# A change to a kernel

A Trainium2 kernel in raw Bass. Each change is traced through the code before it is run; then its result is given, and at the end why.

## The inputs

From the reference program:

~~~python
D_MODEL = 1024
BATCH = 1
SEQ = 256
DEPTH = 2
HEAD_DIM = 64
HG_HEADS = 4
HG_WIDTH = HG_HEADS * HEAD_DIM
HG_CHUNK = 64
ATT_HEADS = 8
ATT_KV_HEADS = 2
ATT_WIDTH = ATT_HEADS * HEAD_DIM
ATT_KV_WIDTH = ATT_KV_HEADS * HEAD_DIM
WINDOW = 128
ROPE_THETA = 10000.0
SG_GROUPS = 4
SG_WIDTH = SG_GROUPS * HEAD_DIM
SG_CHUNK = 128
MIX_WIDTH = HG_WIDTH + ATT_WIDTH + SG_WIDTH
IN_SPLITS = (HG_WIDTH, HG_WIDTH, HG_WIDTH, HG_WIDTH,
             ATT_WIDTH, ATT_KV_WIDTH, ATT_KV_WIDTH,
             SG_WIDTH, SG_WIDTH)
IN_WIDTH = sum(IN_SPLITS)
D_FF = 2816
PLE_DIM = 256
N_NORMS = 8
EPS = 1e-6
MASK_VALUE = -1e30
LB_FLOOR = 1e-30
N_META = 16
N_A_LAYERS = DEPTH // 2
N_B_LAYERS = DEPTH - N_A_LAYERS
CONV_W = 3
N_HEADS = 8
QK_NOPE_DIM = 128
QK_ROPE_DIM = 64
V_DIM = 128
Q_RANK = 384
KV_RANK = 256
Q_BLOCK = 128
N_GROUPS = 8
EXPERTS_PER_GROUP = 8
N_EXPERTS = N_GROUPS * EXPERTS_PER_GROUP
TOP_K_IN_GROUP = 2
D_EXPERT = 256
EXPERT_BLOCK = 128
NORM_EPS = 1e-6
def setup_inputs(seed=0):
    out = dict(first_inputs(seed))
    for name, value in second_inputs(seed + 1).items():
        if name != "x":
            out[name + "_2"] = value
    return out
def setup_inputs(seed=0):
    import zlib
    import numpy as np
    out = dict(_drawn_inputs(seed))
    spreads = {}
    factors = {'attn_sinks': 4.041,
     'norm_mix_g_2': 3.59,
     'norm_ffn_g_2': 3.805,
     'kv_norm_g_2': 8.0,
     'ckv_norm_g_2': 8.0,
     'cq_norm_g_2': 8.0,
     'final_norm_g_2': 2.827}
    for name, (base, spread) in spreads.items():
        noise = np.random.default_rng([zlib.crc32(name.encode()), seed]).standard_normal(out[name].shape)
        drawn = base * np.exp(spread * noise) if base else spread * noise
        out[name] = __import__('jax').numpy.asarray(drawn.astype(out[name].dtype))
    for name, factor in factors.items():
        out[name] = (out[name] * factor).astype(out[name].dtype)
    return out
~~~

## The kernel

This version passes the check below. Parts that the changes do not touch are left out, as marked.

~~~python
from contextlib import ExitStack
import numpy as np
import concourse.bass as bass
from concourse import mybir
F32 = mybir.dt.float32
I32 = mybir.dt.int32
ALU = mybir.AluOpType
ACT = mybir.ActivationFunctionType
AX = mybir.AxisListType
P = 128
D = 1024
KD = D // P
SEQ = 256
DEPTH = 2
META = 16
# ... lines 16 to 24 left out
LN_FLOOR = float(np.log(np.float32(1e-30)))
NG = 8
NE = 64
BLK = 32
TOPK = 2
GROUP = SLOTS
MAX_BLOCKS = NE + (T2 * TOPK) // BLK
MAX_GROUPS = -(-MAX_BLOCKS // GROUP)
# ... lines 33 to 39 left out
C2 = float(np.float32(TWO_PI - C1))
C3 = float(np.float32(TWO_PI - C1 - np.float64(np.float32(C2))))
ROUND = 1.5 * 2.0 ** 23
LEVELS = [64, 32, 16, 8, 4, 2, 1, 0]
def const_table():
# ... lines 45 to 53 left out
    put("ident", (p == c))
    put("ones", np.ones((P, P)))
# ... lines 56 to 60 left out
    first, parts, first_n, n = parts, [], n, 0
# ... lines 62 to 64 left out
    put("iota", np.broadcast_to(c, (P, P)))
    put("block_starts", np.broadcast_to(BLK * (1 + np.arange(8))[None], (P, 8)))
    put("valid", np.concatenate([np.ones((P, 2)), (p < META)], 1))
    put("fold", (p % 32 == c[:, :META]))
    second, parts, second_n, n = parts, first, n, first_n
# ... lines 70 to 72 left out
    first, parts, first_n, n = parts, second, n, second_n
    pos = [np.arange(P) + META, np.arange(P) + META + P, np.minimum(np.arange(P), META - 1)]
    ang = np.stack([q.astype(np.float32)[:, None] * inv2[None] for q in pos], 1).astype(np.float32)
    put("cos2", np.cos(ang.astype(np.float64)).reshape(P, -1))
    put("sin2", np.sin(ang.astype(np.float64)).reshape(P, -1))
    second, parts, n = parts, first, first_n
# ... lines 79 to 85 left out
    put("levels", np.concatenate(masks, 1))
    put("minus_half", np.full((P, 8), -0.5))
    return np.concatenate(parts, 1), np.concatenate(second, 1), at
CONSTS, CONSTS2, CONST_AT = const_table()
NCONST = CONSTS.shape[1]
NCONST2 = CONSTS2.shape[1]
SECOND = ("causal0", "causal1", "causal2", "iota", "block_starts", "valid", "fold", "cos2", "sin2")
ROWS2 = ["norm_mix_g_2", "norm_ffn_g_2", "kv_norm_g_2", "ckv_norm_g_2", "cq_norm_g_2", "conv_w_2",
         "hgrn_lb_logits"]
def expert_parts(gate, up, down):
    layers, experts = gate.shape[:2]
    gu = np.stack([w.reshape(layers, experts, P, 2, 4, 256) for w in (gate, up)], 5)
    gu = gu.transpose(0, 1, 3, 2, 4, 5, 6).reshape(layers, experts, 2, P, PART)
    dn = down.reshape(layers, experts, 2, P, D).transpose(0, 1, 3, 2, 4).reshape(layers, experts, 1, P, PART)
    return np.ascontiguousarray(np.concatenate([gu, dn], 2))
def w_out_rows(w):
    heads = w[:, 256:768].reshape(DEPTH, 2, 4, HD, D).transpose(0, 2, 1, 3, 4).reshape(DEPTH, 512, D)
    return np.ascontiguousarray(np.concatenate([w[:, 0:256], heads, w[:, 768:1024]], 1))
def row_starts(shapes):
    at, n = {}, 0
    for name in ROWS2:
        at[name] = n
# ... lines 108 to 113 stand in the diff
        self.small_loaded = sem("small_loaded")
        self.h_loaded = sem("h_loaded")
        self.gl_ready = sem("gl_ready")
        self.h_half = sem("h_half")
        self.h_turned = sem("h_turned")
        self.xT_act = sem("xT_act")
        self.xT_vec = sem("xT_vec")
        self.h_sq = sem("h_sq")
        self.diag_ready = sem("diag_ready")
        self.r_done = sem("r_done")
        self.y_done = sem("y_done")
        self.y_sq = sem("y_sq")
        self.gate_scaled = sem("gate_scaled")
        self.rows_loaded = sem("rows_loaded")
        self.pad = sem("pad")
        self.h_upd = sem("h_upd")
# ... lines 130 to 202 left out
class MoeSemaphores:
    def __init__(self, sem):
        self.router_loaded = sem("router_loaded")
        self.pe_step = sem("pe_step")
        self.vec_step = sem("vec_step")
        self.act_step = sem("act_step")
        self.routed = sem("routed")
        self.onehot_ready = sem("onehot_ready")
# ... lines 211 to 215 left out
        self.hidden = sem("hidden")
# ... lines 217 to 221 left out
        self.added = sem("added")
def build(nc, A, out):
    ctx = ExitStack()
    with ctx:
        def sb(name, shape, dt=F32):
            return ctx.enter_context(nc.sbuf_tensor(name, shape, dt))
        S = Semaphores(lambda name: ctx.enter_context(nc.semaphore(name)))
# ... lines 229 to 235 left out
        const = sb("const", [P, NCONST])
# ... lines 237 to 240 left out
        arena = sb("arena", [P, ARENA])
        PS = ctx.enter_context(nc.psum_tensor("PS", [P, 8, 512], F32))
# ... lines 243 to 245 left out
        def cst(name):
            o, n = CONST_AT[name]
            return const2[:, o:o + n] if name in SECOND else const[:, o:o + n]
        ident = cst("ident")
# ... lines 250 to 260 left out
        posi = small[:, 106:108].bitcast(I32)
# ... lines 262 to 277 left out
        def take(at, shape):
            n = int(np.prod(shape))
            assert at + n <= ARENA, (at, shape)
            v = arena[:, at:at + n]
            if len(shape) == 2:
                v = v.rearrange("p (a b) -> p a b", a=shape[0])
            elif len(shape) == 3:
                v = v.rearrange("p (a b c) -> p a b c", a=shape[0], b=shape[1])
            elif len(shape) == 4:
                v = v.rearrange("p (a b c d) -> p a b c d", a=shape[0], b=shape[1], c=shape[2])
            return v
# ... lines 289 to 307 left out
        rprod = arena[:, 11264:12288]
# ... lines 309 to 332 left out
        def cols(name, n, first=0):
            return gT2[:, G2[name] + first:G2[name] + first + n]
        def several(name, n):
            return [[ctx.enter_context(nc.semaphore(f"moe{i}_{name}{j}")) for j in range(n)] for i in range(DEPTH)]
        slot_free = several("slot_free", SLOTS)
        gu_loaded, gu_used = several("gu_loaded", 2), several("gu_used", 2)
        HALF = KD // 2
        M = [MoeSemaphores(lambda name: ctx.enter_context(nc.semaphore(f"moe{i}_{name}"))) for i in range(DEPTH)]
        cb = take(0, [2, 2, T2])
        zp = take(1088, [2, T2 + 2])
        cy = take(1636, [2, T2])
        convT = take(2180, [KD, T2])
        rb3, rb3sq = arena[:, 4400:4400 + T2], arena[:, 4672:4672 + T2]
        diag3 = take(4944, [3, P])
        strips = take(5400, [2, 512])
        wr = take(11400, [KD, NG + NE])
        gk = arena[:, 11976:11984]
        lg2 = take(576, [3, NG + NE])
# ... lines 351 to 367 stand in the diff
        hid2 = arena[:, 5680:5936]
        hidT = take(5936, [2, P])
        ysb = arena[:, 6704:7728]
        weightsT = arena[:, 7728:7728 + T2]
        weights_, weights1 = take(8000, [3, P]), take(8400, [3, P])
        wgt = {i: arena[:, 10800 + 4 * i:10803 + 4 * i] for i in range(2)}
        lat = take(0, [3, KV_RANK + ROPE2 + Q_RANK])
        ckvT = take(2112, [2, T2])
        cqT = take(2656, [3, T2])
        krT = arena[:, 3472:3472 + T2]
        qrT = take(3744, [NH2 // 2, T2])
        val = take(4832, [3, NH2 * P])
        qr = take(7904, [3, NH2 * ROPE2])
        qro = take(9440, [3, NH2 * ROPE2])
        kro = take(10976, [3, 2, ROPE2])
        knT, qnT = xT2, xT
# ... lines 384 to 388 left out
        def mla_weights(sp, groups):
# ... lines 390 to 392 left out
            for half in range(2):
                sp.wait_ge(gu_used[0][half], groups * GROUP)
# ... lines 395 to 415 left out
        def mla_pe(pe, turn):
# ... lines 417 to 430 left out
            for t in range(3):
                w = META if t == 2 else P
                for bank, c0 in ((3, 0), (4, P), (5, 320), (6, 320 + P), (7, 320 + 2 * P)):
                    nc.tensor.transpose(PS[:, bank, xcol(t)], lat[0:w, t, c0:c0 + P], ident[0:w, 0:w])
                last = nc.tensor.transpose(PS[:, 0, xcol(t)], kro[0:w, t].rearrange("p a b -> p (a b)"), ident[0:w, 0:w])
# ... lines 436 to 469 left out
            for pair in range(NH2 // 2):
                b = bank_of(n)
                for t in range(3):
                    w = META if t == 2 else P
                    last = nc.tensor.transpose(PS[:, b, xcol(t)], qro[0:w, t, pair * P:(pair + 1) * P], ident[0:w, 0:w])
# ... lines 475 to 492 left out
            def outputs(s):
# ... lines 494 to 496 left out
                for i in range(4):
                    for c in pieces:
                        ck = META if c == 2 else P
                        last = nc.tensor.transpose(PS[0:ck, b + i, c * P:c * P + w], prob[s % 2][0:w, i, xcol(c)], ident[0:w, 0:w])
# ... lines 501 to 518 left out
        def mla_act(act):
# ... lines 520 to 567 left out
            act.dma_start(rows[:, 3, :], A["final_norm_g_2"].unsqueeze(0).to_broadcast([P, D])).then_inc(S.final_loaded, 16)
        def mla_vec(dve, rstd, turned):
            v_, settle = nc.vector, dve.drain
            kv_gain = cols("kv_norm_g_2", 8)
            for u, (t, n) in enumerate(((0, 0), (0, 1), (1, 0), (1, 1))):
                dve.wait_ge(S.h2_turned, H2_TURNED[2] + u + 1)
                v_.tensor_tensor(xT2[:, 4 * n:4 * n + 4, xcol(t)], PS[:, 4 + u, :].rearrange("p (k w) -> p k w", w=P),
                                 kv_gain[:, 4 * n:4 * n + 4].unsqueeze(2).to_broadcast([P, 4, P]), ALU.mult).then_inc(S.h2T_vec, 1)
# ... lines 576 to 584 left out
            def rotate(w, ts, x, heads, out, scratch):
                nt = ts.stop - ts.start
                cs, sn = [cst(n).rearrange("p (t d) -> p t d", d=32)[0:w, ts].unsqueeze(2).to_broadcast([w, nt, heads, 32])
# ... lines 588 to 594 left out
                for e, (a, b, op) in enumerate([(pr[0], pr[1], ALU.subtract), (pr[2], pr[3], ALU.add)]):
                    o = out(e)
                    if o.shape[2] != heads:
                        a, b = a.to_broadcast([w, nt, o.shape[2], 32]), b.to_broadcast([w, nt, o.shape[2], 32])
# ... lines 599 to 626 left out
            def masked(s):
# ... lines 628 to 631 left out
                v_.scalar_tensor_tensor(pv, PS[0:w, b:b + 4, 0:nk], (P + ROPE2) ** -0.5,
                                        cst(f"causal{t}")[0:w, 0:nk].unsqueeze(1).to_broadcast([w, 4, nk]), ALU.mult, ALU.add)
                settle()
                v_.tensor_reduce(smax[0:w, b:b + 4], pv, AX.X, ALU.max)
# ... lines 636 to 638 left out
            for s, (t, hf) in enumerate(STEPS):
# ... lines 640 to 645 left out
                v_.tensor_tensor(xn[0:w, t, hf * 512:(hf + 1) * 512].rearrange("p (h e) -> p h e", e=P),
                                 PS[0:w, b, :].rearrange("p (h e) -> p h e", e=P),
                                 srden[0:w, b:b + 4].unsqueeze(2).to_broadcast([w, 4, P]), ALU.mult).then_inc(S.mla_out, 1)
# ... lines 649 to 662 left out
        def experts(sp, i):
# ... lines 664 to 666 left out
            def gate_up(e, j, half):
                part(e, j, half).then_inc(gu_loaded[i][half], 16)
            def down(e, j):
                part(e, j, 2).then_inc(M[i].dn_loaded, 16)
            for half in range(2):
                for j in range(GROUP):
                    if half == 0:
                        sp.wait_ge(slot_free[i][j], 1)
                    gate_up(slice(j, j + 1), j, half)
            for j in range(GROUP):
                down(slice(j, j + 1), j)
            sp.wait_ge(M[i].routed, 1)
            groups = sp.value_load(ng[0:1, 0:1], min_val=NE // GROUP, max_val=MAX_GROUPS)
            with sp.Fori(1, groups) as g:
                es = [sp.value_load(eid[0:1, bass.ds(g * GROUP + j, 1)], min_val=0, max_val=NE - 1) for j in range(GROUP)]
                for half in range(2):
                    sp.wait_ge(gu_used[i][half], g * GROUP)
                    for j in range(GROUP):
                        gate_up(bass.ds(es[j], 1), j, half)
# ... lines 686 to 705 left out
        def h2_square(b, half_at, t, n):
            act = nc.scalar
            if half_at is not None:
# ... lines 709 to 711 left out
        def meta_copied(dve, b, turned_at, bank, outs):
            dve.wait_ge(S.h2_turned, H2_TURNED[b] + turned_at)
            for dst, gain in outs:
                last = nc.vector.tensor_tensor(dst[:, :, 0:META], PS[:, bank, 0:KD * META].rearrange("p (k w) -> p k w", w=META),
                                               gain.unsqueeze(2).to_broadcast([P, KD, META]), ALU.mult)
            last.then_inc(S.h2T_vec, 1)
        def last_quarter(dve, b, turned_at, gain):
            dve.wait_ge(S.h2_turned, H2_TURNED[b] + turned_at)
            nc.vector.tensor_tensor(xT[:, 4:8, xcol(1)], PS[:, 3, :].rearrange("p (k w) -> p k w", w=P),
                                    gain[:, 4:8].unsqueeze(2).to_broadcast([P, 4, P]), ALU.mult).then_inc(S.h2T_vec, 1)
# ... lines 722 to 725 left out
        def h2_turn(b, t, n, bank, half_at):
# ... lines 727 to 729 left out
            if t == 2:
                for k in range(KD):
                    last = pe.transpose(PS[:, bank, k * META:(k + 1) * META], h[0:META, 2, k * P:(k + 1) * P], ident[0:META, 0:META])
            else:
                for k in range(4):
                    last = pe.transpose(PS[:, bank, k * P:(k + 1) * P], h[:, t, (4 * n + k) * P:(4 * n + k + 1) * P], ident)
            last.then_inc(S.h2_turned, 1)
        def out_projection(pe, i, src, slots):
# ... lines 738 to 744 left out
            def logits(t, ks=range(KD)):
                r = META if t == 2 else P
                for k in ks:
                    last = mm(PS[0:r, 4, t * (NG + NE):(t + 1) * (NG + NE)], lhsT=xT[:, k, xcol(t)], rhs=wr[:, k, :],
# ... lines 749 to 767 left out
            for n in range(2):
                last = mm(PS[0:META, 6 + n, :], lhsT=cst("fold"), rhs=strips[:, n, :], start=True, stop=True)
# ... lines 770 to 786 left out
            logits(1, range(4, KD)).then_inc(M[i].pe_step, 1)
# ... lines 788 to 836 left out
        def moe_act(act, i, r):
# ... lines 838 to 846 left out
            act.wait_ge(M[i].vec_step, 1)
            a_.activation(r8[2], r8[1], ACT.Exp).then_inc(M[i].act_step, 1)
            act.wait_ge(M[i].vec_step, 2)
            a_.activation(r1[4], r1[3], ACT.Exp).then_inc(M[i].act_step, 1)
            act.wait_ge(M[i].routed, 1)
            groups = act.value_load(ng[0:1, 0:1], min_val=NE // GROUP, max_val=MAX_GROUPS)
            act.sem_inc(M[i].y_copied, 1)
            with act.Fori(0, groups) as g:
                act.wait_ge(gu_used[i][1], g * GROUP + GROUP)
                act.wait_ge(M[i].hidden, g + 1)
# ... lines 857 to 862 left out
        def second_vec(dve, rstd, turned):
# ... lines 864 to 869 left out
            for t in range(3):
                w = META if t == 2 else P
                last = v_.tensor_scalar(diag3[0:w, t, 0:w], ident[0:w, 0:w], rs[0:w, t:t + 1], None, ALU.mult)
# ... lines 873 to 893 left out
            moe_vec(dve, 0, 29)
            mla_vec(dve, rstd, turned)
            moe_vec(dve, 1, 33)
            for t in range(2):
                dve.wait_ge(S.h2_sq, 5 + t)
                v_.tensor_scalar(ms[:, t:t + 1], ssq[:, 0, t:t + 1], EPS, None, ALU.add).then_inc(S.ms_ready, 1)
            dve.wait_ge(S.final_loaded, 16)
            for t in range(2):
                dve.wait_ge(S.rstd_ready, 35 + t)
                v_.scalar_tensor_tensor(xn[:, t, :], h[:, t, :], rs[:, t:t + 1], rows[:, 3, :], ALU.mult, ALU.mult).then_inc(S.out_ready, 1)
        def moe_vec(dve, i, r):
            v_, settle = nc.vector, dve.drain
            dve.wait_ge(S.const2_loaded, 16)
            dve.wait_ge(M[i].router_loaded, 48)
            out_vec(dve, i, cols("norm_ffn_g_2", 8, 8 * i))
            v_.memset(lg2, 0.0)
# ... lines 910 to 915 stand in the diff
            def first_of(dst, vals, top, cand, least):
                v_.tensor_tensor(cand, vals, b8(top), ALU.is_equal)
                settle()
                v_.scalar_tensor_tensor(cand, cand, -1000.0, iota8, ALU.mult, ALU.add)
                settle()
# ... lines 921 to 926 stand in the diff
                v_.tensor_scalar(lg2[0:w, t, :], PS[0:w, 4, t * (NG + NE):(t + 1) * (NG + NE)], rs[0:w, t:t + 1], None, ALU.mult)
            settle()
            gl8 = lg2[:, :, 0:NG]
            v_.tensor_reduce(r1[0], gl8, AX.X, ALU.max)
            settle()
            v_.tensor_tensor(r8[1], gl8, b8(r1[0]), ALU.subtract).then_inc(M[i].vec_step, 1)
            first_of(r8[3], gl8, r1[0], r8[0], r1[1])
            settle()
            tmp = e1.rearrange("p t (e g) -> p t e g", e=8)
            v_.tensor_tensor(tmp, lg2[:, :, NG:].rearrange("p t (g e) -> p t e g", g=NG),
                             r8[3].unsqueeze(2).to_broadcast([P, 3, 8, 8]), ALU.mult)
            settle()
            v_.tensor_reduce(r8[4], tmp, AX.X, ALU.add)
            settle()
            v_.tensor_reduce(r1[1], r8[4], AX.X, ALU.max)
            settle()
            first_of(r8[5], r8[4], r1[1], r8[0], r1[2])
            settle()
            v_.scalar_tensor_tensor(r8[6], r8[5], -1e30, r8[4], ALU.mult, ALU.add)
            settle()
            v_.tensor_reduce(r1[2], r8[6], AX.X, ALU.max)
            settle()
            v_.tensor_tensor(r1[3], r1[2], r1[1], ALU.subtract).then_inc(M[i].vec_step, 1)
            first_of(r8[7], r8[6], r1[2], r8[0], r1[5])
            v_.tensor_tensor(r8[8], r8[3], b8(cst("valid")), ALU.mult)
            settle()
            for dst, one in ((e1, r8[5]), (e2, r8[7])):
                v_.tensor_tensor(dst.rearrange("p t (g e) -> p t g e", g=NG), r8[8].unsqueeze(3).to_broadcast([P, 3, 8, 8]),
                                 one.unsqueeze(2).to_broadcast([P, 3, 8, 8]), ALU.mult)
            settle()
            v_.tensor_tensor(msel, e1, e2, ALU.add)
            settle()
# ... lines 959 to 964 stand in the diff
            settle()
            v_.tensor_tensor(r1[6], r1[6], r1[7], ALU.mult)
            settle()
# ... lines 968 to 974 stand in the diff
            settle()
# ... lines 976 to 1021 stand in the diff
                    v_.tensor_scalar(weights1[:, t, :], iota, pos[:, 3 + t:4 + t], wgt[1][:, t:t + 1], ALU.is_equal, ALU.mult)
                settle()
                v_.tensor_tensor(weights_, weights_, weights1, ALU.add).then_inc(M[i].weights_ready, 1)
            def add_outputs(g):
                for t in range(3):
# ... lines 1027 to 1049 stand in the diff
                weights()
                settle()
                selection()
                dve.wait_ge(M[i].silu, g + 1)
                v_.tensor_tensor(hid2, sl, PS[:, 2, DE:2 * DE], ALU.mult).then_inc(M[i].hidden, 1)
                add_outputs(g)
                gathered(g + 1)
            for t, banks in ((0, 6), (1, 0), (2, 2))[0:3 - i]:
                dve.wait_ge(M[i].combined, 3 * groups + t + 1)
                if i == 0 and t < 2:
                    for n in range(2):
                        c = slice(512 * n, 512 * n + 512)
                        v_.tensor_tensor(h[:, t, c], h[:, t, c], PS[:, banks + n, :], ALU.add).then_inc(S.h2_half, 1)
                else:
                    w = META if t == 2 else P
                    v_.tensor_tensor(tile2(h[0:w, t, :]), tile2(h[0:w, t, :]), PS[0:w, banks:banks + 2, :],
                                     ALU.add).then_inc(S.h2_half, 1)
        def second_pe(pe, turn, loaded, dense):
# ... lines 1068 to 1074 left out
            for x in range(KD):
# ... lines 1076 to 1081 left out
                for s in range(3):
# ... lines 1083 to 1085 left out
                    if x == 0 and s == 1:
                        pe.wait_ge(S.diag_ready, 3 * DEPTH + 1)
                        for t in range(3):
                            r = META if t == 2 else P
                            spread_ = mm(PS[:, 7, xcol(t)], lhsT=cst("ones")[0:r, :], rhs=diag3[0:r, t, 0:r], start=True, stop=True)
                        spread_.then_inc(S.r_done, 1)
                last.then_inc(S.conv_products, 1)
                if j == 1:
                    pe.drain().then_inc(unit_free[slot] if slot < 2 else slot_free[0][slot], 1)
            for j in range(2):
                loaded(17, j)
            pe.wait_ge(S.conv_ready, KD - 1)
            out_projection(pe, 0, convT, (0, 1))
            moe_pe(pe, 0)
            mla_pe(pe, turn)
            out_projection(pe, 1, xT, (3, 0))
            moe_pe(pe, 1)
        def dense_rows(src, w, bank, t, width, kk, at=0):
            rows_ = META if t == 2 else P
            for k in range(kk):
                last = nc.tensor.matmul(PS[0:rows_, bank, at:at + width], lhsT=src[:, k, xcol(t)], rhs=w[:, k, 0:width],
                                        start=k == 0, stop=k == kk - 1)
# ... lines 1108 to 1121 stand in the diff
                for k in range(HALF * half, HALF * half + HALF):
                    for t in range(3):
                        w = META if t == 2 else P
                        last = mm(PS[:, half, (k % HALF) * P:(k % HALF + 1) * P], lhsT=xn[0:w, t, k * P:(k + 1) * P],
# ... lines 1126 to 1133 stand in the diff
                w = META if t == 2 else P
                if t == 0:
                    pe.wait_ge(M[i].y_copied, n + 1)
                if bank == 6:
                    pe.wait_ge(M[i].added, 3 * n + t + 1)
                for c in range(2):
                    last = mm(PS[0:w, bank + c, :], lhsT=weightsT[:, P * t:P * t + w], rhs=ysb[:, c * 512:(c + 1) * 512],
                              start=True, stop=True)
                last.then_inc(M[i].combined, 1)
            gu = [ring[:, j, 0:2 * PART].rearrange("p (k w) -> p k w", k=KD) for j in range(GROUP)]
            with pe.Fori(0, groups) as g:
                for half in range(2):
                    pe.wait_ge(M[i].xgT_ready, 2 * g + half + 1)
                    pe.wait_ge(gu_loaded[i][half], g * 64 + 64)
                    for k in range(HALF * half, HALF * half + HALF):
                        for j in range(GROUP):
                            last = mm(PS[BLK * j:BLK * (j + 1), 2, :], lhsT=xgT[:, k, j * BLK:(j + 1) * BLK],
                                      rhs=gu[j][:, k, :], start=k == 0, stop=k == KD - 1)
                            if k % HALF == HALF - 1:
                                last.then_inc(gu_used[i][half], 1)
                combine(g, 0)
                select(g + 2, 0)
                combine(g, 1)
                select(g + 2, 1)
                combine(g, 2)
                pe.wait_ge(M[i].hidden, g + 2)
                for f in range(2):
                    last = nc.tensor.transpose(PS[:, 3, f * P:(f + 1) * P], hid2[:, f * P:(f + 1) * P], ident)
                pe.wait_ge(M[i].weights_ready, g + 1)
                for t in range(3):
                    w = META if t == 2 else P
                    last = nc.tensor.transpose(PS[:, 4, P * t:P * t + w], weights_[0:w, t, :], ident[0:w, 0:w])
# ... lines 1166 to 1168 left out
                for n in range(2):
                    for f in range(2):
                        for j in range(GROUP):
                            w = ring[:, j, 4096:6144].rearrange("p (f n) -> p f n", f=2)
                            last = mm(PS[BLK * j:BLK * (j + 1), 4 + n, :], lhsT=hidT[:, f, j * BLK:(j + 1) * BLK],
# ... lines 1174 to 1180 left out
        def _(sp):
# ... lines 1182 to 1191 left out
            sp.dma_start(const[:, :], A["const_table"]).then_inc(S.const_loaded, 16)
# ... lines 1193 to 1245 left out
        def _(pool):
            nc_ = nc.gpsimd
            def rstd(r, n):
                pool.wait_ge(S.ms_ready, r + 1)
                nc_.tensor_tensor(rs[:, 0:n], ms[:, 0:n], cst("minus_half")[:, 0:n], ALU.pow).then_inc(S.rstd_ready, 1)
            pool.wait_ge(S.const_loaded, 16)
            def power(n, dst, src, count):
                pool.wait_ge(S.ms_ready, n + 1)
                nc_.tensor_tensor(dst, src, cst("minus_half")[:, 0:count], ALU.pow).then_inc(S.rstd_ready, 1)
            with pool.Fori(0, DEPTH) as l:
                pool.wait_ge(S.h_upd, 4 * l + 1)
                pool.sem_inc(S.pad, 1)
                n0 = POWS * l
                power(n0, rsh, msh, 2)
                for i in range(4):
                    nc_.dma_start(rows[:, i, :], A["norm_gains"][bass.ds(l, 1), 2 * i + 1, :].to_broadcast([P, D])).then_inc(S.rows_loaded, 16)
# ... lines 1262 to 1264 left out
                nc_.dma_start(lng[:, :], A["sg_ln_gain"][bass.ds(l, 1), :].to_broadcast([P, 256])).then_inc(S.rows_loaded, 16)
                nc_.dma_start(hgn[:, :], A["hgrn_norm_gain"][bass.ds(l, 1), :].to_broadcast([P, HD])).then_inc(S.rows_loaded, 16)
                nc_.dma_start(sinks[:, :], A["attn_sinks"][bass.ds(l, 1), :].to_broadcast([P, 8])).then_inc(S.rows_loaded, 16)
# ... lines 1268 to 1281 left out
        def _(act):
# ... lines 1283 to 1300 left out
            def ffn(m):
                def one(f, b, first=False):
                    act.wait_ge(S.gate_scaled, FT * m + f + 1)
                    if not first:
# ... lines 1305 to 1440 left out
        def _(dve):
            v_ = nc.vector
            settle = dve.drain
            def rstd(r, n, width, sums=None, sq=None):
                dve.wait_ge(S.square_done, (r - POWS * DEPTH + 2 * DEPTH if sq is None else sq) + 1)
                if sums is not None:
                    v_.tensor_reduce(ss[:, 0:n], sums, AX.X, ALU.add)
# ... lines 1448 to 1458 left out
            def post(l, i, n0, factor, src, made=None):
# ... lines 1460 to 1462 left out
                def half(v, u):
                    return v[:, u // 2, 512 * (u % 2):512 * (u % 2) + 512]
                def gained(u):
                    if made is None:
# ... lines 1467 to 1470 left out
                    v_.scalar_tensor_tensor(half(xn, u), src(u), factor, rows[:, i, 512 * (u % 2):512 * (u % 2) + 512],
# ... lines 1472 to 1476 left out
                def updated(t):
                    settle()
                    dve.wait_ge(S.rstd_ready, POWS * l + n0 + t + 1)
                    for u in (2 * t, 2 * t + 1):
                        v_.scalar_tensor_tensor(half(h, u), half(xn, u), rsy[:, t:t + 1], half(h, u),
# ... lines 1482 to 1487 left out
                if made is None:
# ... lines 1489 to 1495 left out
            def h_copied(q, g0):
                dve.wait_ge(S.h_turned, 4 * q + 4)
                v_.tensor_tensor(xT[:, 4:8, xcol(1)], PS[:, 3, :].rearrange("p (k w) -> p k w", w=P),
                                 gl[:, g0 + 4:g0 + 8].unsqueeze(2).to_broadcast([P, 4, P]), ALU.mult).then_inc(S.xT_vec, 1)
# ... lines 1500 to 1503 left out
            def spread(n, bank):
                for t in range(2):
                    last = v_.tensor_scalar(diag[:, t, :], ident, rsh[:, t:t + 1], None, ALU.mult)
# ... lines 1507 to 1510 left out
            def ffn(m):
                def one(f, b, first=False):
# ... lines 1513 to 1517 left out
                    if not first:
# ... lines 1519 to 1525 left out
            def mixer(l):
                rb2 = rb[:, :].unsqueeze(1).to_broadcast([P, 2, 2 * P])
# ... lines 1528 to 1534 left out
                v_.scalar_tensor_tensor(w1, fs, 0.0, w3, ALU.min, ALU.subtract)
                settle()
                v_.tensor_tensor(w2, w1, fs, ALU.subtract)
# ... lines 1538 to 1549 left out
                for c in range(2):
                    v_.tensor_tensor_scan(w1[:, c, :], cst("ones")[:, 0:1].to_broadcast([P, 256]), w5[:, c, :], 0.0,
# ... lines 1552 to 1554 left out
                def distance(i):
# ... lines 1556 to 1558 left out
                    v_.tensor_tensor(dif[:, i % 2].rearrange("p c (n s) -> p (c n) s", s=2 * s), b,
                                     b[:, :, s - 1:s].to_broadcast([P, n, 2 * s]), ALU.subtract).then_inc(S.hgrn_vec, 1)
# ... lines 1561 to 1568 left out
                def gathered(i):
                    settle()
                    dve.wait_ge(S.hgrn_pe, 10 * l + 1 + i)
                    b = 2 * (i % 2)
                    if i == 0:
                        v_.tensor_copy(att10, PS[:, b:b + 2, 0:256].rearrange("p a (c n) -> p a c n", c=2))
                    else:
                        dve.sem_inc(S.pad, 1)
                        m = cst("levels")[:, (i - 1) * P:i * P].bitcast(I32)
                        v_.copy_predicated(att.rearrange("p a b c q -> p (a b c) q"), m.unsqueeze(1).to_broadcast([P, 8, P]),
                                           PS[:, b:b + 2, :].rearrange("p a (c q) -> p (a c) q", q=P))
                def rotated(n, ts, c0, heads, place):
# ... lines 1581 to 1583 left out
                    cs, sn = [tab[:, ts, :].unsqueeze(2).to_broadcast([P, nt, heads, 32]) for tab in (rope_cos, rope_sin)]
# ... lines 1585 to 1589 left out
                    for e, (a, b, op) in enumerate([(pr[0], pr[1], ALU.subtract), (pr[2], pr[3], ALU.add)]):
# ... lines 1591 to 1602 left out
                def scored(i):
# ... lines 1604 to 1607 left out
                    bias = cst("window")[:, P:2 * P] if i == 0 else cst("window")
                    v_.scalar_tensor_tensor(probs[i], PS[:, 5:7, :].rearrange("p a (h k) -> p (a h) k", k=w), HD ** -0.5,
                                            bias.unsqueeze(1).to_broadcast([P, n, w]), ALU.mult, ALU.add)
                    settle()
                    v_.tensor_reduce(top[:, hs], probs[i], AX.X, ALU.max)
# ... lines 1613 to 1616 left out
                    v_.tensor_tensor(sink[:, hs], sinks[:, hs], top[:, hs], ALU.subtract).then_inc(S.scores_ready, 1)
                def scaled(i):
# ... lines 1619 to 1626 left out
                    v_.tensor_tensor(probs[i], probs[i], inv[:, hs].unsqueeze(2).to_broadcast([P, n, w]),
# ... lines 1628 to 1630 left out
                for i in range(8):
# ... lines 1632 to 1640 left out
                    if i:
                        gathered(i - 1)
                dve.drain().then_inc(S.hgrn_vec, 1)
                scored(0)
                gathered(7)
                dve.drain().then_inc(S.hgrn_vec, 1)
                gathered(8)
# ... lines 1648 to 1654 left out
                v_.tensor_tensor(sgwT, PS[:, 3, :].rearrange("p (g t) -> p g t", g=4),
                                 cst("upto").unsqueeze(1).to_broadcast([P, 4, P]), ALU.mult)
                dve.drain().then_inc(S.sgw_ready, 1)
                dve.wait_ge(S.z_copied, 8 * l + 8)
                v_.tensor_reduce(mean, z[:, :, 1536:1792], AX.X, ALU.add)
# ... lines 1660 to 1666 left out
                v_.tensor_reduce(ss[:, 0:8], wsq.rearrange("p c (h e) -> p (c h) e", e=HD), AX.X, ALU.add)
# ... lines 1668 to 1671 left out
                v_.tensor_tensor(wv, PS[:, 2, :].rearrange("p (n e) -> p n e", e=HD),
                                 rs[:, 0:8].unsqueeze(2).to_broadcast([P, 8, HD]), ALU.mult)
                settle()
                v_.tensor_tensor(wv, wv, hgn[:, :].unsqueeze(1).to_broadcast([P, 8, HD]), ALU.mult)
# ... lines 1676 to 1686 left out
                v_.tensor_tensor(sgm_mix.rearrange("p t (g e) -> p t g e", e=HD),
                                 PS[:, 7, :].rearrange("p (t g e) -> p t g e", t=2, e=HD),
                                 sgb[:, :].unsqueeze(1).unsqueeze(3).to_broadcast([P, 2, 4, HD]), ALU.add)
# ... lines 1690 to 1693 left out
            def ple(l):
                dve.wait_ge(S.proj_done, l + 1)
                def half(u):
                    return sgm[:, u // 2, 512 * (u % 2):512 * (u % 2) + 512]
                def made(u):
                    dve.wait_ge(S.gate_ready, 4 * l + u + 1)
                    v_.tensor_tensor(half(u), half(u), PS[:, 4 + u, :], ALU.mult).then_inc(S.ple_ready, 1)
                post(l, 3, 12, 1.0, half, made)
# ... lines 1702 to 1708 left out
            v_.tensor_tensor(lbt[:, 0:2], lg[:, 0:2], lbt[:, 12:14], ALU.subtract)
            v_.tensor_tensor(lbt[:, 2:4], lg[:, 2:4], lbt[:, 12:14], ALU.subtract).then_inc(S.lb_vec, 1)
# ... lines 1711 to 1716 left out
            v_.tensor_tensor(lb[:, 1, 0, :], lbt[:, 2:4], lbt[:, 10:12], ALU.subtract)
            v_.tensor_tensor(lb[:, 1, 1, :], lbt[:, 0:2], lbt[:, 10:12], ALU.subtract)
# ... lines 1719 to 1721 left out
            v_.tensor_tensor(lb[:, 1, 2, :], lb[:, 1, 1, :], lb[:, 1, 0, :], ALU.subtract)
            v_.tensor_copy(posf, posi)
            settle()
            ang = arena[:, 0:64].rearrange("p (t d) -> p t d", t=2)
            k1 = arena[:, 64:128].rearrange("p (t d) -> p t d", t=2)
            k2 = arena[:, 128:192].rearrange("p (t d) -> p t d", t=2)
            for t in range(2):
                v_.tensor_scalar(ang[:, t, :], cst("inv_freq"), posf[:, t:t + 1], None, ALU.mult)
# ... lines 1730 to 1737 left out
            for k, dst, quarter in ((k1, rope_sin, 0.0), (k2, rope_cos, np.pi / 2)):
# ... lines 1739 to 1744 left out
                v_.tensor_scalar(dst[:, :, :], dst[:, :, :], float(quarter), 3.1415925, ALU.add, ALU.min)
# ... lines 1746 to 1751 left out
            dve.sem_inc(S.h_half, 4)
# ... lines 1753 to 1778 left out
        def _(pe):
            mm = nc.tensor.matmul
            def turn():
                for t in range(3):
                    pe.wait_ge(S.xn_ready, 2 * DEPTH + t + 1)
                    w = META if t == 2 else P
                    for k in range(KD):
                        o = (PS[:, 2 * t + k // 4, (k % 4) * P:(k % 4) * P + P] if t < 2
                             else PS[:, 4, k * w:(k + 1) * w])
                        last = nc.tensor.transpose(o, xn[0:w, t, k * P:(k + 1) * P], ident[0:w, 0:w])
                    last.then_inc(S.xn_turned, 1)
                pe.wait_ge(S.xT_ready, 2 * DEPTH + 1)
            def h_turn(q):
                for t in range(2):
                    for n in range(2):
                        pe.wait_ge(S.h_half, 4 * q + 2 * t + n + 1)
                        for k in range(4):
                            last = nc.tensor.transpose(PS[:, 2 * t + n, k * P:(k + 1) * P],
                                                       h[:, t, (4 * n + k) * P:(4 * n + k + 1) * P], ident)
# ... lines 1798 to 1801 left out
            def spread(n, bank):
                pe.wait_ge(S.diag_ready, n + 1)
                for t in range(2):
                    last = mm(PS[:, bank, t * P:(t + 1) * P], lhsT=cst("ones"), rhs=diag[:, t, :], start=True, stop=True)
# ... lines 1806 to 1808 left out
            def ffn(l, m, u0, n, with_p=False):
# ... lines 1810 to 1823 left out
                def down_part(local, t, n, first=False, final=False):
                    slot, j = (u0 + local // 2) % SLOTS, local % 2
                    w = ring[:, slot, 4096:6144].rearrange("p (j n) -> p j n", j=2)
                    return mm(PS[:, 2 * t + n, :], lhsT=hid[:, j, t * P:(t + 1) * P],
                              rhs=w[:, j, n * 512:(n + 1) * 512], start=first, stop=final,
                              skip_group_check=True)
                def down(f, local, first=False):
                    pe.wait_ge(S.hidden_ready, FT * m + 8 * f[0] + local + 1)
                    for t in range(2):
                        for n in range(2):
                            last = down_part(local, t, n, first)
# ... lines 1835 to 1838 left out
                down([0], 0, first=True)
# ... lines 1840 to 1865 left out
            def mixer(l):
# ... lines 1867 to 1917 left out
                def k_turn():
                    pe.wait_ge(S.roped, 3 * l + 1)
                    for t in range(2):
                        last = nc.tensor.transpose(PS[:, 7, t * P:(t + 1) * P], rot[:, t, 512:640], ident)
                    last.then_inc(S.qk_turned, 1)
                def q_turn(t):
                    pe.wait_ge(S.roped, 3 * l + 2 + t)
                    for j in range(4):
                        last = nc.tensor.transpose(PS[:, 5 + t, j * P:(j + 1) * P], rot[:, t, j * P:(j + 1) * P], ident)
# ... lines 1927 to 1941 left out
                def probs_turn(i):
# ... lines 1943 to 1945 left out
                    for n in range(8):
                        last = nc.tensor.transpose(PS[:, b + n // 4, (n % 4) * P:(n % 4 + 1) * P], p[:, n * P:(n + 1) * P], ident)
# ... lines 1948 to 1958 left out
                def rows_turn(n):
                    pe.wait_ge(S.xn_ready, 2 * l + n + 1)
                    for k in range(2):
                        for t in range(2):
                            c0 = 768 * n + k * P
                            last = nc.tensor.transpose(PS[:, 5 + n, k * 256 + t * P:k * 256 + (t + 1) * P],
                                                       xn[:, t, c0:c0 + P], ident)
# ... lines 1966 to 1996 left out
                for g in range(4):
                    last = nc.tensor.transpose(PS[:, 3, g * P:(g + 1) * P], sgw[:, g, :], ident)
# ... lines 1999 to 2046 left out
            def p_turn(l):
# ... lines 2048 to 2050 left out
                for t in range(2):
                    for k in range(2):
                        last = nc.tensor.transpose(PS[:, 7, k * 256 + t * P:k * 256 + (t + 1) * P], pv[:, t, k * P:(k + 1) * P], ident)
# ... lines 2054 to 2074 left out
            for f in unit_free:
                pe.sem_inc(f, 1)
            pe.wait_ge(S.const_loaded, 16)
            pe.wait_ge(S.small_loaded, 16 * (2 + len(ROWS2)))
            nc.tensor.transpose(PS[:, 0, 0:P], gT1[:, :], ident)
            nc.tensor.transpose(PS[:, 1, 0:n_rows2], gT2[0:n_rows2, :], ident[0:n_rows2, 0:n_rows2]).then_inc(S.rowsT_done, 1)
# ... lines 2081 to 2111 left out
~~~

## The check

Each version is built for the chip and then run in the instruction-level simulator with its race detector on. The run must end, and the outputs must be finite and agree with the reference within bounds. A version can fail by a data race, a semaphore race, a deadlock, NaN or inf, wrong values, a read of memory that it has not written, or a refusal by the build. The simulator fills memory that was never written with NaN and refuses most reads of bytes that still belong to an earlier tile. The race detector takes semaphore waits and drains, with what follows from them, as order. Queue order serves between TensorE's matmuls and transposes, except in the row-tile case below; on another engine it does not order a compute instruction's write after an earlier compute instruction's read, whatever the distance. It also counts as data races, when nothing orders them, two engines on one PSUM bank and 32-partition quadrant, reads included; two matmuls from different row tiles of one tiling mode into one bank and quadrant; and two Pool instructions in which different Q7 cores both read or both write the same 16 partitions, the cores being counted from each operand's start partition. A wait on an engine's compute instruction covers its earlier compute instructions. Most reads of SBUF or PSUM bytes last written under another tensor's name are refused, padding included.

## Change 1, to the kernel above

~~~diff
--- before.py
+++ after.py
@@ -108,6 +108,7 @@
         n += int(np.prod(shapes[name])) // P
     return at, n
 ARENA = 12288
+WARM = CONST_AT["levels"][0]
 class Semaphores:
     def __init__(self, sem):
         self.const_loaded = sem("const_loaded")
@@ -351,17 +352,20 @@
         r8 = [take(800 + 24 * i, [3, 8]) for i in range(10)]
         r1 = [arena[:, 1044 + 4 * i:1047 + 4 * i] for i in range(12)]
         e1, e2, msel, rsel, ta, tb = [take(1100 + 192 * i, [3, NE]) for i in range(6)]
+        e12 = take(1100, [2, 3, NE])
+        tab = take(1868, [2, 3, NE])
+        rank6, slot6, over6, extra6 = [arena[:, 3280 + 6 * i:3286 + 6 * i].rearrange("p (a t) -> p a t", a=2) for i in range(4)]
         sums = take(1100 + 192 * 2, [5, NE])
         thr = take(2252, [NE, 8])
         nextra, xend, xstart, first_slot, extra_slot = [arena[:, 2764 + 64 * i:2828 + 64 * i] for i in range(5)]
-        dg = arena[:, 3084:3148]
+        dg = arena[:, 8800:8864]
         endcol = arena[:, 3148:3149]
         cmpe = arena[:, 3152:3184]
         eid = arena[:, 3184:3280].bitcast(I32)
-        ng = arena[:, 3280:3281].bitcast(I32)
-        pos = arena[:, 3292:3298]
-        cmpk = arena[:, 3300:3308]
-        ngf = arena[:, 3308:3309]
+        ng = arena[:, 3150:3151].bitcast(I32)
+        pos = arena[:, 3304:3310]
+        cmpk = arena[:, 3140:3148]
+        ngf = arena[:, 3149:3150]
         oh1, onehot = take(3312, [3, P]), take(3696, [3, P])
         xgT = take(4400, [KD, P])
         sl = arena[:, 5424:5680]
@@ -910,6 +914,7 @@
             settle()
             h2_rstd(dve, 2 * i + 1, r)
             iota = cst("iota")
+            v_.tensor_scalar(first_slot, iota[:, 0:NE], float(BLK), None, ALU.mult)
             iota8 = iota[:, 0:8].unsqueeze(1).to_broadcast([P, 3, 8])
             def b8(v):
                 return v.unsqueeze(2).to_broadcast([P, 3, 8])
@@ -921,6 +926,14 @@
                 v_.tensor_reduce(least, cand, AX.X, ALU.min)
                 settle()
                 v_.tensor_tensor(dst, cand, b8(least), ALU.is_equal)
+            def first_selection():
+                for t in range(3):
+                    v_.tensor_scalar(oh1[:, t, :], iota, pos[:, t:t + 1], None, ALU.is_equal)
+                settle()
+                for t in range(3):
+                    last = v_.scalar_tensor_tensor(onehot[:, t, :], iota, pos[:, 3 + t:4 + t], oh1[:, t, :],
+                                                   ALU.is_equal, ALU.add)
+                last.then_inc(M[i].onehot_ready, 1)
             dve.wait_ge(M[i].pe_step, 1)
             for t in range(3):
                 w = META if t == 2 else P
@@ -959,6 +972,9 @@
             v_.tensor_tensor(sums[:, 3, :], msel[:, 0, :], msel[:, 1, :], ALU.add)
             settle()
             v_.tensor_tensor(sums[:, 4, :], sums[:, 3, :], msel[:, 2, :], ALU.add).then_inc(M[i].vec_step, 1)
+            v_.tensor_tensor(tab, e12, first_slot.unsqueeze(1).unsqueeze(1).to_broadcast([P, 2, 3, NE]), ALU.mult)
+            settle()
+            v_.tensor_reduce(slot6, tab, AX.X, ALU.add)
             dve.wait_ge(M[i].act_step, 2)
             v_.tensor_reduce(r1[6], r8[2], AX.X, ALU.add)
             v_.tensor_scalar(r1[7], r1[4], 1.0, None, ALU.add)
@@ -968,7 +984,18 @@
             v_.reciprocal(wgt[0], r1[6])
             settle()
             v_.tensor_tensor(wgt[1], wgt[0], r1[4], ALU.mult)
+            rank = PS[:, 6, 0:192].rearrange("p (t e) -> p t e", t=3).unsqueeze(1).to_broadcast([P, 2, 3, NE])
             dve.wait_ge(M[i].pe_step, 2)
+            v_.tensor_tensor(tab, e12, rank, ALU.mult)
+            settle()
+            v_.tensor_reduce(rank6, tab, AX.X, ALU.add)
+            settle()
+            v_.tensor_scalar(over6, rank6, float(BLK), float(BLK * MAX_BLOCKS), ALU.is_ge, ALU.mult)
+            v_.tensor_tensor(pos.rearrange("p (a t) -> p a t", a=2), rank6, slot6, ALU.add)
+            settle()
+            v_.tensor_tensor(pos.rearrange("p (a t) -> p a t", a=2), pos.rearrange("p (a t) -> p a t", a=2), over6, ALU.add)
+            settle()
+            first_selection()
             cnt = PS[:, 6, 192:256]
             v_.tensor_tensor(thr, cnt.unsqueeze(2).to_broadcast([P, NE, 8]),
                              cst("block_starts").unsqueeze(1).to_broadcast([P, NE, 8]), ALU.is_gt)
@@ -976,46 +1003,23 @@
             v_.tensor_reduce(nextra, thr, AX.X, ALU.add)
             settle()
             v_.tensor_tensor_scan(xend, cst("ones")[:, 0:NE], nextra, 0.0, ALU.mult, ALU.add)
-            v_.tensor_scalar(first_slot, iota[:, 0:NE], float(BLK), None, ALU.mult)
-            settle()
-            v_.tensor_tensor(xstart, xend, nextra, ALU.subtract)
+            settle()
             v_.tensor_tensor(dg, xend, ident[:, 0:NE], ALU.mult)
             v_.tensor_scalar(cmpk, iota[:, 0:8], float(GROUP), xend[:, NE - 1:NE], ALU.mult, ALU.is_lt)
-            v_.tensor_scalar(ta, PS[:, 6, 0:192].rearrange("p (t e) -> p t e", t=3), float(BLK), None, ALU.is_ge)
-            settle()
-            v_.scalar_tensor_tensor(extra_slot, xstart, float(BLK), first_slot, ALU.mult, ALU.subtract)
+            settle()
             v_.tensor_reduce(endcol, dg, AX.X, ALU.add)
             v_.tensor_reduce(ngf, cmpk, AX.X, ALU.add)
             settle()
-            v_.tensor_scalar(extra_slot, extra_slot, float(BLK * (NE - 1)), None, ALU.add)
+            v_.tensor_scalar(cmpe[0:NE, :], iota[0:NE, 0:32], endcol[0:NE, :], None, ALU.is_ge).then_inc(M[i].vec_step, 1)
             v_.tensor_scalar(ngf, ngf, float(NE // GROUP), None, ALU.add)
-            v_.tensor_tensor(rsel, PS[:, 6, 0:192].rearrange("p (t e) -> p t e", t=3),
-                             first_slot.unsqueeze(1).to_broadcast([P, 3, NE]), ALU.add)
-            settle()
-            v_.tensor_scalar(cmpe[0:NE, :], iota[0:NE, 0:32], endcol[0:NE, :], None, ALU.is_ge).then_inc(M[i].vec_step, 1)
+            v_.tensor_copy(eid[:, 0:NE], iota[:, 0:NE])
+            settle()
             v_.tensor_copy(ng, ngf)
-            v_.tensor_copy(eid[:, 0:NE], iota[:, 0:NE])
-            v_.tensor_tensor(ta, ta, extra_slot.unsqueeze(1).to_broadcast([P, 3, NE]), ALU.mult)
-            settle()
-            v_.tensor_tensor(rsel, rsel, ta, ALU.add)
-            settle()
-            v_.tensor_tensor(ta, e1, rsel, ALU.mult)
-            v_.tensor_tensor(tb, e2, rsel, ALU.mult)
-            settle()
-            v_.tensor_reduce(pos[:, 0:3], ta, AX.X, ALU.add)
-            v_.tensor_reduce(pos[:, 3:6], tb, AX.X, ALU.add)
-            settle()
-            def selection(first=False):
-                if not first:
-                    v_.tensor_scalar(pos, pos, -float(P), None, ALU.add)
-                settle()
-                for t in range(3):
-                    v_.tensor_scalar(oh1[:, t, :], iota, pos[:, t:t + 1], None, ALU.is_equal)
-                settle()
-                for t in range(3):
-                    last = v_.scalar_tensor_tensor(onehot[:, t, :], iota, pos[:, 3 + t:4 + t], oh1[:, t, :],
-                                                   ALU.is_equal, ALU.add)
-                last.then_inc(M[i].onehot_ready, 1)
+            v_.tensor_tensor(xstart, xend, nextra, ALU.subtract)
+            def selection():
+                v_.tensor_scalar(pos, pos, -float(P), None, ALU.add)
+                settle()
+                first_selection()
             def weights():
                 for t in range(3):
                     v_.tensor_scalar(weights_[:, t, :], iota, pos[:, t:t + 1], wgt[0][:, t:t + 1], ALU.is_equal, ALU.mult)
@@ -1027,23 +1031,37 @@
                     w = META if t == 2 else P
                     dve.wait_ge(M[i].combined, 3 * g + t + 1)
                     v_.tensor_tensor(tile2(h[0:w, t, :]), tile2(h[0:w, t, :]), PS[0:w, 6:8, :], ALU.add).then_inc(M[i].added, 1)
-            def gathered(n):
-                for half in range(2):
+            def gathered(n, only=None):
+                for half in range(2) if only is None else (only,):
                     ks = slice(HALF * half, HALF * half + HALF)
                     dve.wait_ge(M[i].selected, 2 * n + half + 1)
                     v_.tensor_tensor(xgT[:, ks], PS[:, half, :].rearrange("p (k w) -> p k w", w=P),
                                      gk[:, ks].unsqueeze(2).to_broadcast([P, HALF, P]), ALU.mult).then_inc(M[i].xgT_ready, 1)
-            selection(first=True)
+            dve.sem_inc(M[i].hidden, 1)
+            dve.sem_inc(M[i].added, 1)
+            gathered(0, 0)
+            dve.wait_ge(M[i].pe_step, 3)
+            v_.tensor_scalar(eid[:, NE:NE + 32], PS[:, 7, 0:32], float(NE - 1), None, ALU.min).then_inc(M[i].routed, 1)
+            gathered(0, 1)
             v_.memset(ysb, 0.0)
             v_.memset(weightsT, 0.0)
             settle()
-            dve.wait_ge(M[i].pe_step, 3)
-            v_.tensor_scalar(eid[:, NE:NE + 32], PS[:, 7, 0:32], float(NE - 1), None, ALU.min).then_inc(M[i].routed, 1)
+            v_.scalar_tensor_tensor(extra_slot, xstart, float(BLK), first_slot, ALU.mult, ALU.subtract)
+            settle()
+            v_.tensor_scalar(extra_slot, extra_slot, float(BLK * (NE - 1)), None, ALU.add)
+            settle()
+            v_.tensor_tensor(tab, e12, extra_slot.unsqueeze(1).unsqueeze(1).to_broadcast([P, 2, 3, NE]), ALU.mult)
+            v_.tensor_scalar(over6, rank6, float(BLK), None, ALU.is_ge)
+            settle()
+            v_.tensor_reduce(extra6, tab, AX.X, ALU.add)
+            v_.tensor_tensor(pos.rearrange("p (a t) -> p a t", a=2), rank6, slot6, ALU.add)
+            settle()
+            v_.tensor_tensor(extra6, extra6, over6, ALU.mult)
+            settle()
+            v_.tensor_tensor(pos.rearrange("p (a t) -> p a t", a=2), pos.rearrange("p (a t) -> p a t", a=2), extra6, ALU.add)
+            settle()
             dve.wait_ge(M[i].routed, 1)
             groups = dve.value_load(ng[0:1, 0:1], min_val=NE // GROUP, max_val=MAX_GROUPS)
-            dve.sem_inc(M[i].hidden, 1)
-            dve.sem_inc(M[i].added, 1)
-            gathered(0)
             dve.wait_ge(S.xn2_ready, i + 1)
             with dve.Fori(0, groups) as g:
                 dve.wait_ge(M[i].y_copied, g + 1)
@@ -1108,14 +1126,17 @@
             return last
         def moe_pe(pe, i):
             mm = nc.tensor.matmul
+            def warm(n):
+                for _ in range(n):
+                    mm(PS[:, 5, :], lhsT=ident, rhs=const[:, WARM:WARM + 512], start=True, stop=True)
+            warm(9)
             pe.wait_ge(M[i].vec_step, 3)
             mm(PS[:, 6, 192:256], lhsT=cst("ones"), rhs=sums[:, 4, :], start=True, stop=True)
             mm(PS[:, 6, 0:64], lhsT=cst("before"), rhs=msel[:, 0, :], start=True, stop=True)
             mm(PS[:, 6, 64:192], lhsT=cst("before"), rhs=sums[:, 1:3, :], start=True, stop=False)
             last = mm(PS[:, 6, 64:192], lhsT=cst("ones"), rhs=sums[:, 0:4:3, :], start=False, stop=True)
             last.then_inc(M[i].pe_step, 1)
-            pe.wait_ge(M[i].vec_step, 4)
-            mm(PS[:, 7, 0:32], lhsT=cst("ones")[0:NE, :], rhs=cmpe[0:NE, :], start=True, stop=True).then_inc(M[i].pe_step, 1)
+            warm(4)
             def select(n, half):
                 if half == 0:
                     pe.wait_ge(M[i].onehot_ready, n)
@@ -1126,8 +1147,10 @@
                                   rhs=onehot[0:w, t, :], start=t == 0, stop=t == 2)
                 last.then_inc(M[i].selected, 1)
             pe.wait_ge(S.xn2_ready, i + 1)
-            for half in range(2):
-                select(1, half)
+            select(1, 0)
+            pe.wait_ge(M[i].vec_step, 4)
+            mm(PS[:, 7, 0:32], lhsT=cst("ones")[0:NE, :], rhs=cmpe[0:NE, :], start=True, stop=True).then_inc(M[i].pe_step, 1)
+            select(1, 1)
             pe.wait_ge(M[i].routed, 1)
             groups = pe.value_load(ng[0:1, 0:1], min_val=NE // GROUP, max_val=MAX_GROUPS)
             def combine(n, t, bank=6):
~~~

### Trace

1. The hunks in order:
 - `WARM`: a column offset into `const`.
 - Arena names: `e12` 1100:1484, `tab` 1868:2252, `rank6`/`slot6`/`over6`/`extra6` 3280:3304. Moved: `dg` 8800:8864, `ng` 3150, `pos` 3304:3310, `cmpk` 3140:3148, `ngf` 3149.
 - `first_slot` is written earlier, and `first_selection` is defined early.
 - `slot6` is reduced after `vec_step` 3.
 - `rank6`, `over6`, `pos` and the first onehot come straight after `pe_step` 2 (bank 6).
 - The block count is reordered around `vec_step` 4.
 - `gathered` takes `only`. The initial `hidden`/`added` increments, the `eid` write with `routed`, both first gathers and the two memsets change order. The extra slots are computed after the memsets.
 - PE: `warm(9)` and `warm(4)` go to bank 5. `select(1, 0)` moves before the block-id matmul in bank 7, and `select(1, 1)` after it.

2. `WARM`. "levels" is not in `SECOND`, so it lies in `const`. The uses `(i - 1) * P:i * P` reach i=8, so it has at least 1024 columns and the 512 read fit. `CONST_AT` is built above this line. The generating lines for the masks are left out.

3. Arena overlaps. `e1` and `e2` are 192 columns each from 1100, so `e12` is exactly both. `tab` is exactly the old `ta` and `tb`, and `thr` starts at 2252. `extra_slot` ends at 3084, `cmpk` ends at 3148, then come `endcol` 3148, `ngf` 3149, `ng` 3150 and `cmpe` 3152. `pos` ends at 3310 and `oh1` starts at 3312. `weights1` ends at 8784, below `dg`. No live pair among these overlaps.

4. Early `first_slot` at 2956:3020 lies inside `convT` (2180:4356), which PE reads in `out_projection`. The write follows `out_vec` and `h2_rstd`, which consume the projection. The exact wait is in left-out lines, so nothing rests on it. In layer 1 those columns belong to `cqT`, used well before the output projection.

5. Is the new first selection arithmetically right? `slot6` is 32·e, `rank6` is the rank inside the expert. `over6` adds 32·81 = 2592 where rank ≥ 32. The first window is positions 0..127, experts 0 to 3, and overflow tokens belong in extra slots from 2048 up, so both positions lie outside the window. Later `pos` is recomputed as `rank6 + slot6 + extra6·over6`, with `extra_slot` = 32·xstart − 32·e + 2016. In the old form the sum was rank + 32e + that same term, so the values agree.

6. Are there DVE drains between dependent operations? `tab` write, `settle`, `slot6`. Then several `settle`s before `tab` is rewritten. `rank6`, `settle`, `over6` and `pos`, `settle`, `pos` again, `settle`, selection. In the late block each dependent pair has a `settle`. `ngf`, `settle`, `ng`. `xstart` to `extra_slot` crosses the `settle` after the memsets. These close. All shapes are [P,2,3,64] reducing to [P,2,3], and one PSUM tensor input at most is used.

7. Do the waits form a cycle? PE: `onehot_ready` 1, `selected` 1, `vec_step` 4, `pe_step` 3, `selected` 2, `routed`. DVE: onehot, `vec_step` 4, wait `selected` 1, wait `pe_step` 3, `routed`, wait `selected` 2. Every wait looks back to an increment already issued. `xn2_ready` now gates PE earlier. Its producer is left out, but the ACT lines printed from `vec_step` 1 through `routed` do not raise it. No cycle appears.

8. Banks. `warm` writes bank 5. The logits in bank 4 have been issued before `moe_pe` and need every quarter of `xT`, so the transposed copies have been waited for. Other users of bank 5 in `out_projection` are left out. During `warm(4)` DVE reads bank 6 only. `select(1, 1)` writes bank 1 while DVE reads bank 0 or 7. Bank 7 is next written by `combine`, which follows `pe.wait_ge(M[i].routed, 1)`. That increment sits on the `eid` instruction that reads bank 7, and it also covers the earlier reads of bank 6. This closes.

9. The memsets. Before the change: `v_.memset(ysb, 0.0)`, `v_.memset(weightsT, 0.0)`, `settle()`, then the `eid` write with `.then_inc(M[i].routed, 1)`. Any engine past `routed` was ordered after the zeros. Now the order is `eid` with `routed`, `gathered(0, 1)`, then the two memsets and `settle`. Who reads those bytes first?
 PE, in trip g=0, runs `combine(g, 0)`: `lhsT=weightsT[:, P * t:P * t + w], rhs=ysb[:, ...]`, meaning to multiply zeros. What orders it after the memsets?

10. The waits of PE from `routed` up to that read, with values:
 - `routed` ≥ 1: raised by `eid`, before the memsets.
 - `xgT_ready` ≥ 1 and ≥ 2: raised by `gathered(0, 0)` and `gathered(0, 1)`, both before the memsets.
 - `gu_loaded` ≥ 64: raised by SP's weight loads. Group 0 waits for `slot_free`, raised by PE in layer 0's own pass.
 - `y_copied` ≥ 1: `act.sem_inc(M[i].y_copied, 1)`, after ACT's own `routed` wait and a value load only.
 - `added` ≥ 1: `dve.sem_inc(M[i].added, 1)`, now placed before `gathered(0, 0)`.
 None is raised by a DVE instruction at or after the memsets.

11. Could a later DVE increment still stand in between? The next DVE increments are in the loop: `weights_ready`, `onehot_ready` 2, `hidden` 2. PE waits for `onehot_ready` inside `select(g + 2, 0)`, after `combine(g, 0)`; for `hidden` g+2 and `weights_ready` later still. So `combine(0, 0)` is unordered with both memsets. The `settle()` drains DVE itself and tells PE nothing. The architecture page of the Trainium skill says engines run in parallel and synchronise only through semaphores, and that unsynchronised access to one memory is a real hazard.

12. Likely timing does not help: the 64 gate/up matmuls probably outlast the memsets, but the detector takes waits and drains as order, not time. From `combine(0, 1)` on, PE has passed `onehot_ready` 2, which covers the memsets, so only the first combine is exposed. It is exposed on every schedule, in layer 0 already.

13. Remaining: `ng` and `eid[:, 0:NE]` are written before the `eid` instruction that raises `routed`, so their loads are covered. `xn2_ready` is still waited by DVE before the loop updates `h`.

14. Weighing: arithmetic, space, banks and progress close on the printed lines, except the left-out history of bank 5. The moved memsets lost the `routed` increment that published them, and `combine(0, 0)` reads `ysb` and `weightsT` with nothing ordering it. The forecast is a data race in SBUF between DVE's memsets and PE's first combine.

Verdict before the run: it fails with a data race (chance of passing: 5 in 100).

### Result

The version failed with a data race.

~~~text
RaceCondition: Single-core race (core 0)
READ(arena) without proper synchronization with prior op WRITE(arena) which is DVE instruction #775, but this READ is only synchronized with DVE instructions through #774.
Prior Instruction I-2822 : DVE Memset out=[dt.float32@arena_set+6704:[[12288, 128], [1, 1024]]] mode=Const constant=0 
Current Instruction I-5123 :  PE Matmult wait:S[moe0_added]>=R[PE_tmp_5120] out=[dt.float32@PS_set+3072:[[4096, 128], [1, 512]]] in=[dt.float32@arena_set+6704:[[12288, 128], [1, 512]], dt.float32@arena_set+7728:[[12288, 128], [1, 128]]] start_tensor_calc=True stop_tensor_calc=True tile_size=(128, 128) tile_position=(0, 0) 
~~~

## Trying a fix

Steps 9 to 12 found this fault. DVE instruction #775 in the message is the `ysb` memset (column 6704). The PE matmul is `combine(0, 0)`; its wait on `moe0_added` covers DVE only through #774. `added` must be raised after both memsets.

~~~diff
--- before.py
+++ after.py
@@ -1039,5 +1039,4 @@
                                      gk[:, ks].unsqueeze(2).to_broadcast([P, HALF, P]), ALU.mult).then_inc(M[i].xgT_ready, 1)
             dve.sem_inc(M[i].hidden, 1)
-            dve.sem_inc(M[i].added, 1)
             gathered(0, 0)
             dve.wait_ge(M[i].pe_step, 3)
@@ -1046,5 +1045,5 @@
             v_.memset(ysb, 0.0)
             v_.memset(weightsT, 0.0)
-            settle()
+            dve.drain().then_inc(M[i].added, 1)
             v_.scalar_tensor_tensor(extra_slot, xstart, float(BLK), first_slot, ALU.mult, ALU.subtract)
             settle()
~~~

The drain follows both memsets and raises the 1 that `combine(0, 0)` already awaits, so both operands are published. The count is unchanged. Nothing DVE awaits before the drain needs `added`: PE issues both first selections and the block-id matmul earlier, so no cycle appears. The remaining risk is a fault the first one hid, mainly in layer 1: bank 5's left-out history under `warm`, or the reused arena columns. A pass is likely. Chance of passing: 87 in 100.

The patched version passed the check.

The run confirms that raising the first `added` from the drain behind both memsets closes the race; the patched version was not run on a chip. One sentence of the try is false: the failed combine's wait on `moe0_added` covers DVE at most up to the early increment, which stood before `gathered(0, 0)`. The order through #774, the multiply of `gathered(0, 1)` just before the memset, comes from the wait for `xgT_ready` 2. Nor must it be `added`: any DVE increment made on the drain behind both memsets, or after it, that PE awaits before `combine(0, 0)` would serve. The patch cures the fault. The order it adds is the one that `combine(0, 0)` needs, and both memsets stay below `routed`. It gives up the early first increment of `added`. The early `hidden` increment needs no mending on the printed lines. No run tested the other hunks alone.

## Why change 1 failed

Before the change both memsets and a `settle()` preceded the `eid` write with `routed`, and `added` too, so that any engine past either was ordered after the zeros.

Rule, from the architecture page of the Trainium skill: engines are ordered only by semaphores, and unsynchronised access to one memory is a real hazard. The chip is exposed as well, though the gate/up matmuls may usually hide it (not run).

The trace in hindsight. Steps 9 to 11 decided it, by listing each wait from `routed` to `combine(0, 0)` with the increment that meets it.

Step 12 is false in "the 64 gate/up matmuls". Per trip there are 8 values of `k` times 4 of `j`, so 32, and only 16 follow the `xgT_ready` 2 wait. The finding did not use the count.

Step 2 rested on left-out mask lines, and steps 4, 7 and 8 partly on left-out waits or bank 5 users. The patched version keeps `WARM`, the arena moves, the early `first_slot` and the reordered PE waits, so those doubts close for the check.

To carry over. When an initialising write moves below the increment that published it, list every wait the first reader on another engine passes and find one raised after the write. A drain on the writer's engine does not by itself order the reader on another engine; an increment, on the drain or after it, that the reader waits for does.
